# A change to a kernel

A Trainium2 kernel in Tile for eight cores. Each change is traced through the code before it is run; then its result is given, and at the end why.

## The inputs

From the reference program:

~~~python
D_MODEL = 1024
BATCH = 1
SEQ = 512
DEPTH = 1
SSM_HEADS = 16
SSM_HEAD_DIM = 64
SSM_WIDTH = SSM_HEADS * SSM_HEAD_DIM
SSM_GROUPS = 2
SSM_STATE = 128
SSM_CONV = 4
SSM_CHUNK = 256
SSM_CONV_WIDTH = SSM_WIDTH + 2 * SSM_GROUPS * SSM_STATE
MLA_HEADS = 8
MLA_Q_RANK = 384
MLA_KV_RANK = 256
MLA_NOPE_DIM = 128
MLA_ROPE_DIM = 64
MLA_V_DIM = 128
MLA_WIDTH = MLA_HEADS * MLA_V_DIM
MIX_WIDTH = SSM_WIDTH + MLA_WIDTH
ATTN_BLOCK = 128
ROPE_THETA = 10000.0
IN_SPLITS = (SSM_WIDTH, SSM_CONV_WIDTH, SSM_HEADS, MLA_Q_RANK, MLA_KV_RANK, MLA_ROPE_DIM)
IN_WIDTH = sum(IN_SPLITS)
PEER_HEADS = 8
PEER_N_KEYS = 128
PEER_N_EXPERTS = PEER_N_KEYS ** 2
PEER_HALF_DIM = 128
PEER_TOPK = 16
PEER_TOKEN_BLOCK = 128
DEEPNORM_ALPHA = (2.0 * DEPTH) ** 0.25
DEEPNORM_BETA = (8.0 * DEPTH) ** -0.25
NORM_EPS = 1e-5
kernel_name = 'hybrid_ssd_mla_peer_block'
~~~

The reference program's inputs, by name, type and shape, before any split over the cores:

~~~text
x: bfloat16 [1, 512, 1024]
ln_in_g: bfloat16 [1024]
ln_in_b: bfloat16 [1024]
w_in: bfloat16 [1, 1024, 3280]
conv_w: bfloat16 [1, 4, 1536]
conv_b: bfloat16 [1, 1536]
dt_bias: bfloat16 [1, 16]
a_log: bfloat16 [1, 16]
d_skip: bfloat16 [1, 16]
ssm_norm_g: bfloat16 [1, 1024]
q_norm_g: bfloat16 [1, 384]
w_q_b: bfloat16 [1, 384, 1536]
kv_norm_g: bfloat16 [1, 256]
w_kv_b: bfloat16 [1, 256, 2048]
w_out: bfloat16 [1, 2048, 1024]
ln_mix_g: bfloat16 [1, 1024]
ln_mix_b: bfloat16 [1, 1024]
w_query: bfloat16 [1, 1024, 2048]
sub_keys: bfloat16 [1, 8, 2, 128, 128]
u_table: bfloat16 [1, 16384, 1024]
v_table: bfloat16 [1, 16384, 1024]
ln_ffn_g: bfloat16 [1, 1024]
ln_ffn_b: bfloat16 [1, 1024]
~~~

## The kernel

This version passes the check below. Parts that the changes do not touch are left out, as marked.

~~~python
import numpy as np
from concourse import mybir
import concourse.bass as bass
AL = mybir.AluOpType
AF = mybir.ActivationFunctionType
F32, F16, BF, I32 = mybir.dt.float32, mybir.dt.float16, mybir.dt.bfloat16, mybir.dt.int32
X = mybir.AxisListType.X
G8 = [list(range(8))]
ALPHA = 2.0 ** 0.25
EPS = 1e-5
def input_shard_spec():
    ax = ("core_a", "core_b", "hbm")
    return {
        "x": (None, ax, None), "u_table": (None, ax, None), "v_table": (None, ax, None),
        "w_q_b": (None, None, ax), "w_kv_b": (None, None, ax),
        "a_log": (None, ax), "d_skip": (None, ax),
        "w_query": (None, None, ax), "sub_keys": (None, ax, None, None, None),
    }
def tables():
    import ml_dtypes
    f16 = np.zeros((128, 520), np.float16)
    p = np.arange(128)[:, None]
# ... lines 23 to 32 left out
    half = 32
# ... lines 34 to 50 left out
def kernel(tc, ins, outs):
    nc = tc.nc
    V_, S_, T_, P_ = nc.vector, nc.scalar, nc.tensor, nc.gpsimd
    i_ = {k: ins[k] for k in ins}
    tsel, t16, t32, tcs, tit, tbf = tables()
    dsel = nc.inline_tensor(tsel, "csel")
    dbf = nc.inline_tensor(tbf, "cbf")
    d16, d32 = nc.inline_tensor(t16, "c16"), nc.inline_tensor(t32, "c32")
    dcs, dit = nc.inline_tensor(tcs, "ccs"), nc.inline_tensor(tit, "cit")
    pid = nc.partition_id()
    grp = pid // 4
    with tc.sbuf_pool(name="big", bufs=1) as pool, tc.sbuf_pool(name="sm", bufs=1) as sm, \
            tc.psum_pool(name="ps", bufs=1) as psp:
        def T(name, shape, dt, off):
            return pool.tile(shape, dt, name=name, offset=off)
        def ps(shape=(128, 512), dt=F32, tag="m"):
            return psp.tile(list(shape), dt, name="ps_" + tag, tag=tag, bufs={"m": 4, "pj": 3, "s": 1}[tag])
        xt = T("xt", [64, 1024], BF, 40960)
        ht = T("ht", [64, 1024], F16, 43008)
        hx = [T(f"hx{h}", [128, 8, 256], F16, 57344 + 4096 * h) for h in range(2)]
        wm = T("wm", [128, 8, 512], BF, 65536)
        wl = T("wl", [128, 8, 720], BF, 73728)
        UT = T("UT", [128, 16, 8, 128], BF, 0)
        Wo = T("Wo", [128, 16, 1024], BF, 86016)
        C0 = 118784
        c16 = sm.tile([128, 520], F16, name="c16t")
        c32 = sm.tile([128, 256], F32, name="c32t")
        rows = sm.tile([13, 128], BF, name="rows")
        rowc = sm.tile([12, 128], BF, name="rowc")
        cbr = sm.tile([1, 384], BF, name="cbr")
        half = sm.tile([1, 512], BF, name="half")
        rowa = sm.tile([16, 128], BF, name="rowa")
        rowb = sm.tile([16, 128], BF, name="rowb")
        hd = sm.tile([80, 4], BF, name="hd")
        selt = sm.tile([128, 66], F16, name="selt")
        skn = sm.tile([128, 2, 128], BF, name="skn")
        subkT = sm.tile([128, 256], BF, name="subkT")
        Wq = T("Wq", [128, 8, 256], BF, 78848)
        cbf = sm.tile([128, 512], BF, name="cbft")
        lnt = [sm.tile([128, 256], BF, name=f"ln{b}") for b in range(2)]
        wqb = T("wqb", [128, 3, 256], BF, 32768)
        wkb = T("wkb", [128, 2, 256], BF, 34304)
        cst = T("cst", [128, 512], F16, 35328)
        cso = sm.tile([128, 64], F16, name="cso")
        idb = sm.tile([128, 128], BF, name="idb")
        S_.dma_start(out=c16[:, 0:128], in_=d16[:, 0:128])
        w_in = i_["w_in"][0].rearrange("(k p) n -> p k n", p=128)
        nc.sync.dma_start(out=xt[:], in_=i_["x"][0])
        nc.sync.dma_start(out=rowa[0:8, :], in_=i_["ln_in_g"].rearrange("(k p) -> k p", p=128))
        S_.dma_start(out=rowa[8:16, :], in_=i_["ln_in_b"].rearrange("(k p) -> k p", p=128))
        nc.sync.dma_start(out=wl[:, :, 0:400], in_=w_in[:, :, 2560:2960])
        nc.sync.dma_start(out=wl[:, :, 400:720], in_=w_in[:, :, 2960:3280])
        S_.preload_act_table_set("natural_log_exp_and_others")
        P_.dma_start(out=rows[0:3, :], in_=i_["q_norm_g"].rearrange("o (k p) -> (o k) p", p=128))
        P_.dma_start(out=rows[3:5, :], in_=i_["kv_norm_g"].rearrange("o (k p) -> (o k) p", p=128))
        P_.dma_start(out=hd[64:80, 0:1], in_=i_["dt_bias"].rearrange("o h -> h o"))
        P_.dma_start(out=hd[0:2, 2:3], in_=i_["d_skip"].rearrange("o h -> h o"))
        aex = sm.tile([2, 1], F32, name="aex")
        P_.dma_start(out=hd[0:2, 1:2], in_=i_["a_log"].rearrange("o h -> h o"))
        nc.sync.dma_start(out=cbf[:, 128:512], in_=dbf[:, 128:512])
        nc.sync.dma_start(out=c16[:, 128:520], in_=d16[:, 128:520])
        nc.sync.dma_start(out=rows[5:13, :], in_=i_["ssm_norm_g"].rearrange("o (k p) -> (o k) p", p=128))
        def load_wm(j, o):
            nc.sync.dma_start(out=wm[:, :, j * 128:(j + 1) * 128], in_=w_in[:, :, bass.ds(o, 128)])
        load_wm(0, pid * 128 + 1024)
        nc.sync.dma_start(out=cso[:], in_=dcs[:, bass.ds(pid * 64, 64)])
        cw, cb = i_["conv_w"][0], i_["conv_b"]
        wq_ = i_["w_q_b"][0].rearrange("(k p) n -> p k n", p=128)
        wo = i_["w_out"][0].rearrange("(k p) n -> p k n", p=128)
        u = i_["u_table"][0].rearrange("(n p) (k e) -> p n k e", p=128, e=128)
        def gate(dst, src):
            P_.tensor_copy(dst, src)
        def load_2(src):
            gate(wm[0:1, 0, 128:129], src[:, 0:1])
            gate(rowc[0:1, 0:1], src[:, 0:1])
            load_wm(1, grp * 128 + 2048)
            for j, o in enumerate([pid * 128, grp * 128 + 1024, grp * 128 + 1280]):
                nc.sync.dma_start(out=rowc[4 * j:4 * j + 4, :], in_=cw[:, bass.ds(o, 128)])
                nc.sync.dma_start(out=cbr[:, j * 128:(j + 1) * 128], in_=cb[:, bass.ds(o, 128)])
            nc.sync.dma_start(out=selt[:], in_=dsel[:, bass.ds(pid * 66, 66)])
        def load_3(src):
            gate(wqb[0:1, 0, 0:1], src)
            gate(wkb[0:1, 0, 0:1], src)
            gate(cst[0:1, 0:1], src)
            gate(wm[0:1, 0, 384:385], src)
            gate(wm[0:1, 0, 256:257], src)
            load_wm(2, grp * 128 + 2304)
            nc.sync.dma_start(out=wqb[:, :, 0:192], in_=wq_)
            nc.sync.dma_start(out=wkb[:], in_=i_["w_kv_b"][0].rearrange("(k p) n -> p k n", p=128))
            nc.sync.dma_start(out=cst[:], in_=dcs[:, :])
            load_wm(3, pid * 128)
        def load_4(src):
            gate(Wo[0:1, 0:16:4, 0:1], src.unsqueeze(2))
            for h in (0, 1, 2, 3):
                nc.sync.dma_start(out=Wo[:, 4 * h:4 * h + 4, :], in_=wo[:, 4 * h:4 * h + 4, :])
            for j, n in enumerate(["ln_mix_g", "ln_mix_b"]):
                nc.sync.dma_start(out=rowb[8 * j:8 * j + 8, :], in_=i_[n].rearrange("o (k p) -> (o k) p", p=128))
        def load_5():
            for b, n in enumerate("gb"):
                for q in range(4):
                    nc.sync.dma_start(out=lnt[b][q * 32:(q + 1) * 32, :],
                                      in_=i_[f"ln_ffn_{n}"][0, q * 256:(q + 1) * 256].partition_broadcast(32))
        def load_u(ks, src=None):
            if src is not None:
                V_.tensor_copy(UT[0:1, 2 * ks[0]:2 * ks[-1] + 1:2, 0, 0:1], src.unsqueeze(2))
            for i in ks:
                nc.sync.dma_start(out=UT[:, 2 * i:2 * i + 2], in_=u[:, 2 * i:2 * i + 2])
        id16, mask01 = c16[:, 0:128], c16[:, 128:256]
        idbf, onesbf, mnb = idb[:], cbf[:, 128:256], cbf[:, 256:384]
        pav, iot = c32[:, 0:128], c32[:, 128:256].bitcast(I32)
        selB, s4, selh = c16[0:66, 256:512], c16[0:66, 512:516], cbf[0:2, 384:512]
        NOS = mybir.DependencyInfo(mybir.DependencyClass.NoSync, mybir.DependencyReason.DATA)
        def table_after(name, *insts):
            t = S_.preload_act_table_set(name)
            for inst in insts:
                tc.add_manual_dep(t.ins, inst.ins.name, NOS, reason="table set")
        eps = sm.tile([128, 4], F32, name="eps")
# ... lines 168 to 170 left out
        V_.memset(eps[:, 3:4], 0.5)
        def rsq_pool(dst, var):
            P_.tensor_scalar(out=dst, in0=var, scalar1=EPS, scalar2=None, op0=AL.add)
            P_.tensor_tensor(out=dst, in0=dst, in1=eps[:, 2:3], op=AL.pow)
        def rsq_act(dst, var, scale=1.0):
            S_.activation(dst, var, AF.Ln, bias=eps[:, 0:1], scale=scale)
            S_.activation(dst, dst, AF.Exp, scale=-0.5)
        def exch(pairs, kind):
            with tc.collective(replica_groups=G8, shared_outs=[d[:] for d, _, _ in pairs], sems=1) as cc:
                inc = 0
                for d, s, pat in pairs:
                    inc += cc.remote_dma_broadcast_einops(d[:], s, remote_sem=cc.sems[0], **{kind: pat})
                cc.wait_inc(cc.sems[0], inc, acquire=[d[:] for d, _, _ in pairs])
        def exch2(pairs, kind):
            with tc.collective(replica_groups=G8, shared_outs=[d[:] for d, _, _ in pairs], sems=len(pairs)) as cc:
                incs = [cc.remote_dma_broadcast_einops(d[:], a, remote_sem=cc.sems[n], **{kind: pat})
                        for n, (d, a, pat) in enumerate(pairs)]
                for n, (d, a, pat) in enumerate(pairs):
                    cc.wait_inc(cc.sems[n], incs[n], acquire=[d[:]])
# ... lines 190 to 192 left out
        warm = T("warm", [128, 512], F16, L1)
# ... lines 194 to 196 left out
        st = sm.tile([64, 2, 6], F32, name="st")
        mv = sm.tile([64, 4], F32, name="mv")
        hdf = sm.tile([80, 4], F32, name="hdf")
        aneg = sm.tile([2, 1], F32, name="aneg")
        hTo = sm.tile([128, 8, 64], F16, name="hTo")
# ... lines 202 to 208 left out
        qp = T("qp", [128, 512], F16, L1 + 1024)
# ... lines 210 to 213 left out
        dv, dm = [T(n, [2, 512], F32, D0 + 2048 * i) for i, n in enumerate(["dv", "dm"])]
        acu = T("acu", [2, 512], F32, D0 + 7168)
        dec = T("dec", [128, 2, 1280], F16, A0 + 4096)
        M = T("M", [128, 2, 1280], F16, A0 + 9216)
# ... lines 218 to 222 left out
        PT = T("PT", [128, 4, 512], F16, A0)
# ... lines 224 to 226 left out
        vec = sm.tile([128, 13], F32, name="vec")
        vecc = sm.tile([128, 12], F32, name="vecc")
        veca = sm.tile([128, 16], F32, name="veca")
        vecb = sm.tile([128, 16], F32, name="vecb")
        gbm = sm.tile([128, 2, 8, 64], F16, name="gbm")
        gS = sm.tile([128, 8, 64], F16, name="gS")
        ho = sm.tile([128, 8, 64], F16, name="ho")
        acT = sm.tile([128, 20], F32, name="acT")
        nac = sm.tile([128, 8], F32, name="nac")
        stat = sm.tile([128, 4, 4], F32, name="stat")
        SC = 192.0 ** -0.5
# ... lines 238 to 240 left out
        def proj(w, m=128):
            o = ps((m, 512), tag="pj")
            for k in range(8):
                T_.matmul(o[:], w(k), hk(k), start=(k == 0), stop=(k == 7))
            return o
        def rope(o, dst, tmp, cs):
            V_.tensor_tensor(out=tmp[:, 0, :], in0=o[0:64, :], in1=cs[0:64, :], op=AL.mult)
            V_.tensor_tensor(out=tmp[:, 1, :], in0=o[64:128, :], in1=cs[64:128, :], op=AL.mult)
            V_.tensor_tensor(out=dst[0:64, :], in0=tmp[:, 0, :], in1=tmp[:, 1, :], op=AL.add)
        ET = mybir.EngineType
        with tc.manual_schedule(engines={ET.PE, ET.DVE, ET.Activation, ET.SP}):
            wps = ps(tag="s")
            for i in range(11):
                T_.matmul(wps[:], warm[:, 0:128], warm[:], start=True, stop=True)
            for b in range(2):
                V_.bn_stats(st[:, b, :], xt[:, b * 512:(b + 1) * 512])
            V_.bn_aggr(mv[:, 0:2], st[:])
            S_.activation(mv[:, 2:3], mv[:, 1:2], AF.Ln, bias=eps[0:64, 0:1])
            S_.activation(mv[:, 2:3], mv[:, 2:3], AF.Exp, scale=-0.5)
            for b in range(2):
                V_.tensor_scalar(out=ht[:, b * 512:(b + 1) * 512], in0=xt[:, b * 512:(b + 1) * 512], scalar1=mv[:, 0:1],
                                 scalar2=mv[:, 2:3], op0=AL.subtract, op1=AL.mult)
            V_.tensor_copy(idb[:], id16)
            pt = [ps((128, 256), F16) for h in range(2)]
            for k in range(8):
                T_.transpose(pt[k // 4][:, (k % 4) * 64:(k % 4 + 1) * 64], ht[:, k * 128:(k + 1) * 128], id16[0:64, 0:64])
            rbf = ps((128, 16), BF)
            T_.transpose(rbf[:], rowa[:], idbf[0:16, 0:16])
            V_.tensor_copy(veca[:], rbf[:])
            for k in range(8):
                if k < 4:
                    V_.tensor_scalar(out=hTo[:, k, :], in0=pt[0][:, k * 64:(k + 1) * 64], scalar1=veca[:, k:k + 1],
                                     scalar2=veca[:, 8 + k:9 + k], op0=AL.mult, op1=AL.add)
                else:
                    S_.activation(hTo[:, k, :], pt[1][:, (k - 4) * 64:(k - 3) * 64], AF.Identity, bias=veca[:, 8 + k:9 + k],
                                  scale=veca[:, k:k + 1])
            exch2([(hx[h], hTo[:, 4 * h:4 * h + 4].rearrange("p d t -> p (d t)"), "R p f -> S p R f") for h in range(2)],
                  "repeat")
            load_2(hTo[0:1, 4, 0:3])
            V_.memset(lo[64:128, 5, :], 0.0)
            V_.memset(half[:], 0.5)
            V_.memset(ah[:], 0.0)
            V_.memset(qp[64:128, :], 0.0)
            V_.memset(dm[:], 1.0)
            pl, pk, pt5 = ps((128, 3, 64)), ps((128, 2, 64)), ps((128, 64), tag="pj")
            for (c, r0, m) in ((656, 0, 64), (0, 64, 16)):
                for k in range(8):
                    T_.matmul(pt5[r0:r0 + m, :], wl[:, k, c:c + m], hTo[:, k, :], start=(k == 0), stop=(k == 7))
            for j in range(5):
                for k in range(8):
                    T_.matmul((pl[:, j, :] if j < 3 else pk[:, j - 3, :]), wl[:, k, 16 + j * 128:144 + j * 128], hTo[:, k, :], start=(k == 0), stop=(k == 7))
            V_.tensor_copy(hdf[64:80, 0:1], hd[64:80, 0:1])
            D_ = slice(64, 80)
            V_.tensor_scalar(out=dq[0][D_], in0=pt5[D_, :], scalar1=hdf[D_, 0:1], scalar2=None, op0=AL.add)
            S_.activation(dq[1][D_], dq[0][D_], AF.Abs)
            V_.tensor_tensor(out=kt[:, 0, :], in0=pt5[0:64, :], in1=cso[0:64, :], op=AL.mult)
            V_.tensor_tensor(out=kt[0:32, 1, :], in0=pt5[32:64, :], in1=cso[96:128, :], op=AL.mult)
            V_.tensor_tensor(out=kt[32:64, 1, :], in0=pt5[0:32, :], in1=cso[64:96, :], op=AL.mult)
            V_.tensor_tensor(out=lo[0:64, 5, :], in0=kt[:, 0, :], in1=kt[:, 1, :], op=AL.subtract)
            rbf = ps((128, 13), BF)
# ... lines 301 to 324 left out
            conv, act = [], []
            def conv_in(j, cp):
                o = proj(lambda k: wm[:, k, j * 128:(j + 1) * 128])
                uu = T(f"u{j}", [128, 528], F16, C0 + j * 1056)
                V_.memset(uu[:, 0:3], 0.0)
                cp(uu[:, 3:515], o[:])
                conv.append(uu)
            def conv_out(j, tag="pj"):
                o = ps(tag=tag)
                for t in range(4):
                    T_.matmul(o[:], diag[:, j * 4 + t, :], conv[j][:, t:t + 512], start=(t == 0), stop=False)
                T_.matmul(o[:], cbr[:, j * 128:(j + 1) * 128], half[:], start=False, stop=True)
                a = T(f"cv{j}", [128, 512], F16, C0 + 6272 + 1024 * j)
                S_.activation(th[j][:], o[:], AF.Tanh)
                act.append(a)
                return lambda: V_.scalar_tensor_tensor(out=a[:], in0=th[j][:], scalar=1.0, in1=o[:], op0=AL.add, op1=AL.mult)
            conv_in(0, V_.tensor_copy)
            V_.tensor_scalar(out=ho[:], in0=hTo[:], scalar1=ALPHA, scalar2=None, op0=AL.mult)
            V_.tensor_scalar(out=gS[:], in0=vec[:, 5:13].unsqueeze(2).to_broadcast([128, 8, 64]), scalar1=0.5, scalar2=None, op0=AL.mult)
            rbf = ps((128, 12), BF)
            T_.transpose(rbf[:], rowc[:], idbf[0:12, 0:12])
            V_.tensor_scalar(out=vecc[:], in0=rbf[:], scalar1=0.5, scalar2=None, op0=AL.mult)
            for j in range(12):
                V_.tensor_scalar(out=diag[:, j, :], in0=id16, scalar1=vecc[:, j:j + 1], scalar2=None, op0=AL.mult)
            conv_in(1, S_.copy)
            silu0 = conv_out(0)
            pd = ps((66, 512))
            T_.matmul(pd[:], selt[:], lk(5), start=True, stop=True)
            silu0()
            V_.tensor_tensor_scan(acu[:], dm[:], pd[0:2, :], 0.0, AL.mult, AL.add)
            V_.tensor_copy(wqb[:, :, 192:224], wqb[:, :, 160:192])
            V_.tensor_copy(wqb[:, :, 224:256], wqb[:, :, 128:160])
            V_.tensor_scalar(out=ah[0:2, :], in0=acu[:], scalar1=aex[:], scalar2=None, op0=AL.mult)
            V_.scalar_tensor_tensor(out=ah[32:34, :], in0=acu[:], scalar=aex[:], in1=ah[0:2, :], op0=AL.mult, op1=AL.subtract)
            S_.copy(ah[64:66, :], pd[64:66, :])
            conv_in(2, S_.copy)
            okn = ps()
            for k in range(2):
                T_.matmul(okn[:], wkb[:, k, 0:128], lk(3 + k), start=(k == 0), stop=(k == 1))
            S_.copy(kn[:], okn[:])
            oq = ps()
# ... lines 366 to 381 left out
            def seg_in(e, js, tag):
                o = ps(tag=tag)
                c = 0
                for j in js:
                    w = 512 - 128 * j
                    T_.matmul(o[:, c:c + w], selB[:, e * 128:(e + 1) * 128], ah[:, j * 128:512], start=True, stop=False,
                              skip_group_check=True)
                    T_.matmul(o[:, c:c + 128], mnb, idbf, start=False, stop=True, skip_group_check=True)
                    seg[e, j] = o[:, c:c + w]
                    c += w
            def decay(e, j):
                w = 512 - 128 * j
                S_.activation(dec[:, e, off[j]:off[j] + w], seg[e, j], AF.Exp, bias=nac[:, 2 * j + e:2 * j + e + 1])
            sco = {}
            def scores(i, tag):
                w = 128 * (i + 1)
                o = sco[i] = ps(tag=tag)
                sl = slice(i * 128, (i + 1) * 128)
                T_.matmul(o[:, 0:w], qn[:, sl], kn[:, 0:w], start=True, stop=False)
                T_.matmul(o[:, i * 128:w], idbf, mnb, start=False, stop=True, skip_group_check=True)
                T_.matmul(o[:, 0:w], qp[:, sl], lg[:, 0:2 * i + 2, 320:384], start=False, stop=True)
                V_.tensor_reduce(out=stat[:, i, 0:1], in_=o[:, 0:w], axis=X, op=AL.max)
                V_.tensor_scalar(out=stat[:, i, 1:2], in0=stat[:, i, 0:1], scalar1=-SC, scalar2=None, op0=AL.mult)
            def softmax(i):
                w = 128 * (i + 1)
                S_.activation(Pm[:, i, 0:w], sco[i][:, 0:w], AF.Exp, bias=stat[:, i, 1:2], scale=SC, accum_out=stat[:, i, 2:3])
            def normal(i):
                w = 128 * (i + 1)
                V_.reciprocal(stat[:, i, 3:4], stat[:, i, 2:3])
                V_.tensor_scalar(out=Pm[:, i, 0:w], in0=Pm[:, i, 0:w], scalar1=stat[:, i, 3:4], scalar2=None, op0=AL.mult)
            def cbm(js, tag):
                o = ps(tag=tag)
                c = 0
                for j in js:
                    w = 512 - 128 * j
                    T_.matmul(o[:, c:c + w], BT[:, j * 128:(j + 1) * 128], CT[:, j * 128:512], start=True, stop=True,
                              skip_group_check=True)
                    c += w
                return o[:, 0:c]
            def mul(e, a, src):
                b = a + src.shape[-1]
                V_.tensor_tensor(out=M[:, e, a:b], in0=dec[:, e, a:b], in1=src, op=AL.mult)
# ... lines 424 to 441 left out
            ov = ps(tag="pj")
# ... lines 443 to 448 left out
                o = ps((128, 512), F16, tag="pj")
# ... lines 450 to 454 left out
            xp = ps((128, 512), F16, tag="pj")
# ... lines 456 to 458 left out
            o = ps(tag="pj")
# ... lines 460 to 505 left out
            exch([(rS, yS[:].rearrange("p (s f) -> p s f", s=8), A2A)], "rearrange")
            def u_tr(n, act=None):
                o = ps((128, 8, 128), BF)
                for k in range(8):
                    T_.transpose(o[:, k, :], UT[:, n, k, :], idbf)
                if n % 2 if act is None else act:
                    S_.copy(UT[:, n], o[:])
                else:
                    V_.tensor_copy(UT[:, n], o[:])
# ... lines 515 to 519 left out
            rsb = sm.tile([128, 64], F32, name="rsb")
            st2 = sm.tile([128, 3, 64], F32, name="st2")
            mr = sm.tile([128, 2, 64], F16, name="mr")
            rm = T("rm", [128, 8, 64], F16, 70656)
            pS, pn = [ps(tag="pj"), ps(tag="pj")], ps((128, 64))
            pM = ps(tag="pj")
# ... lines 526 to 556 left out
            V_.tensor_tensor(out=st2[:, 0, :], in0=mr[:, 0, :], in1=mr[:, 0, :], op=AL.mult)
            V_.scalar_tensor_tensor(out=st2[:, 1, :], in0=pm[:, 64:128], scalar=1.0 / 1024, in1=st2[:, 0, :], op0=AL.mult, op1=AL.subtract)
            S_.activation(st2[:, 2, :], st2[:, 1, :], AF.Ln, bias=eps[:, 0:1])
            S_.activation(mr[:, 1, :], st2[:, 2, :], AF.Exp, scale=-0.5)
            V_.tensor_tensor(out=r16[:], in0=r16[:], in1=bc(mr[:, 0, :], 8), op=AL.subtract)
            V_.tensor_tensor(out=r16[:], in0=r16[:], in1=gbm[:, 0], op=AL.mult)
            xa = [T(f"xa{h}", [128, 8, 256], F16, 32768 + 4096 * h) for h in range(2)]
            for h in hs:
                V_.tensor_tensor(out=x2T[:, h], in0=r16[:, h], in1=bc(mr[:, 1, :], 4), op=AL.mult)
                V_.tensor_tensor(out=x2T[:, h], in0=x2T[:, h], in1=gbm[:, 1, h], op=AL.add)
            exch2([(xa[h], x2T[:, 4 * h:4 * h + 4].rearrange("p d t -> p (d t)"), "R p f -> S p R f") for h in range(2)], "repeat")
            S_.preload_act_table_set("gelu_and_others")
            Vx = T("Vx", [128, 16, 1024], BF, C0)
            V_.tensor_copy(Vx[0:1, 0:16:4, 0:1], x2T[0:1, 4, 0:4].unsqueeze(2))
            V_.tensor_copy(UT[0:1, 10:15:2, 0, 0:1], x2T[0:1, 4, 0:3].unsqueeze(2))
            for n in range(4, 10):
                u_tr(n)
            x2 = sm.tile([128, 512], F16, name="x2")
            o = ps((128, 512), F16)
            for d in range(8):
                for h in range(2):
                    c = h * 256 + (d % 2) * 128
                    T_.transpose(o[(d // 2) * 32:(d // 2 + 1) * 32, c:c + 128], x2T[:, d, h * 32:(h + 1) * 32], id16)
            S_.copy(x2[:], o[:])
            wps = ps(tag="s")
            for i in range(4):
                T_.matmul(wps[:], UT[:, i, 0, :], UT[:, i, 0:4, :], start=True, stop=True)
        with tc.manual_schedule(engines={ET.PE, ET.SP}):
            xk = lambda k: xa[k // 4][:, :, (k % 4) * 64:(k % 4 + 1) * 64]
            v = i_["v_table"][0].rearrange("(n p) d -> p n d", p=128)
            E0 = C0 + 49152
            iot16 = T("iot16", [128, 128, 16], F16, E0)
            load_u((5, 6, 7))
            nc.sync.dma_start(out=iot16[:], in_=dit[:, :].rearrange("p (n t) -> p n t", t=16))
            for h in range(4):
                nc.sync.dma_start(out=Vx[:, h * 4:(h + 1) * 4, :], in_=v[:, h * 4:(h + 1) * 4, :])
            load_5()
            o = ps((128, 256), BF)
            for h in range(2):
                T_.transpose(o[:, h * 128:(h + 1) * 128], skn[:, h, :], idbf)
            V_.tensor_copy(subkT[:], o[:])
            hg = T("hg", [128, 16, 512], F16, C0 + 32768)
            xc = lambda k: xa[k // 4][:, :, (k % 4) * 64:(k % 4 + 1) * 64].rearrange("p r (c t) -> p c r t", c=4)
            gelu = []
            def u_mm(i):
                o = ps(tag="pj")
                for k in range(8):
                    T_.matmul(o[:], UT[:, i, k, :], xc(k), start=(k == 0), stop=(k == 7))
                gelu.append(S_.activation(hg[:, i, :], o[:], AF.Gelu))
# ... lines 606 to 614 left out
            for a in range(2):
                o = ps()
                for ii in range(2):
                    i = 2 * a + ii
                    for h in range(2):
                        T_.matmul(o[:, (2 * ii + h) * 128:(2 * ii + h + 1) * 128], qT[:, h, i * 128:(i + 1) * 128],
                                  subkT[:, h * 128:(h + 1) * 128], start=True, stop=True)
                V_.scalar_tensor_tensor(out=pk0[:, a * 4:(a + 1) * 4, :].bitcast(I32),
                                        in0=o[:].bitcast(I32).rearrange("p (a b) -> p a b", b=128), scalar=~0x7F,
                                        in1=iot.unsqueeze(1).to_broadcast([128, 4, 128]),
                                        op0=AL.bitwise_and, op1=AL.bitwise_or)
            for i in range(5):
                u_mm(i)
                u_tr(10 + i, True)
            u_tr(15, True)
            for g in range(8):
                d = t16_[:, g // 2, g % 2, :]
                V_.max(d[:, 0:8], pk0[:, g, :])
# ... lines 633 to 636 left out
            nm = sm.tile([128, 4, 2, 1], F32, name="nm")
            V_.tensor_scalar(out=tv[:].bitcast(I32), in0=t16_[:].bitcast(I32), scalar1=~0x7F, scalar2=None, op0=AL.bitwise_and)
            V_.tensor_scalar(out=ti[:, :, 0, :], in0=t16_[:, :, 0, :].bitcast(I32), scalar1=0x7F, scalar2=7,
                             op0=AL.bitwise_and, op1=AL.logical_shift_left)
            V_.tensor_scalar(out=ti[:, :, 1, :], in0=t16_[:, :, 1, :].bitcast(I32), scalar1=0x7F, scalar2=None, op0=AL.bitwise_and)
            V_.tensor_copy(nm[:, :, 0, :], tv[:, :, 0, 0:1])
            V_.tensor_scalar(out=nm[:, :, 1, :], in0=tv[:, :, 1, 0:1], scalar1=1.0, scalar2=None, op0=AL.add)
            V_.tensor_tensor(out=tv[:], in0=tv[:], in1=nm[:].to_broadcast([128, 4, 2, 16]), op=AL.subtract)
            NCD = 54
# ... lines 646 to 672 left out
            sme = sm.tile([128, 4, 2], F32, name="sme")
# ... lines 674 to 695 left out
            pg = [sm.tile([128, 64], F16, name=f"pg{c}") for c in range(4)]
            exch([(pg[c], pks[c * 32:c * 32 + 16, :, :], "R k S f -> S (R k) f") for c in range(4)], "rearrange")
            AI = T("AI", [128, 4, 128, 16], F16, 86016)
            BJ = T("BJ", [128, 4, 128, 16], F16, 102400)
# ... lines 700 to 702 left out
            AS = T("AS", [128, 8, 16], F16, 73728)
            AR = T("AR", [128, 16, 16], F16, 73984)
            U_AT = [(5, 6, 7, 8), (9, 10), (11, 12), (13,)]
            for c in range(4):
                bc = lambda z, n: z[:, c * 16:(c + 1) * 16].unsqueeze(1).to_broadcast([128, n, 16])
                V_.tensor_tensor(out=BJ[:, c], in0=iot16[:], in1=bc(pg[1], 128), op=AL.is_equal)
                V_.tensor_tensor(out=AS[:], in0=iot16[:, 0:8, :], in1=bc(pg[3], 8), op=AL.is_equal)
                V_.tensor_tensor(out=AR[:], in0=iot16[:, 0:16, :], in1=bc(pg[0], 16), op=AL.is_equal)
                V_.tensor_tensor(out=AR[:], in0=AR[:], in1=bc(pg[2], 16), op=AL.mult)
                V_.tensor_tensor(out=AI[:, c].rearrange("p (s r) t -> p s r t", s=8), in0=AS[:].unsqueeze(2).to_broadcast([128, 8, 16, 16]),
                                 in1=AR[:].unsqueeze(1).to_broadcast([128, 8, 16, 16]), op=AL.mult)
                for i in U_AT[c]:
                    u_mm(i)
                for b in range(4):
                    o = ps()
                    for t in range(4):
                        T_.matmul(o[:, t * 128:(t + 1) * 128], BJ[:, c, :, b * 4 + t], AI[:, c, :, b * 4 + t], start=True, stop=True)
                    dst, src = Gs[c][:, :, :, b * 4:b * 4 + 4], o[:].rearrange("p (t s i) -> p s i t", t=4, s=8)
                    if (c, b) in ((2, 3), (3, 0), (3, 2)):
                        V_.tensor_copy(dst, src)
                    else:
                        S_.copy(dst, src)
                with tc.collective(replica_groups=G8, shared_outs=[Gr[c]], sems=1) as cc:
                    inc = cc.remote_dma_broadcast_einops(Gr[c].rearrange("p s i t -> p s (i t)"),
                                                         Gs[c][:].rearrange("p s i t -> p s (i t)"),
                                                         remote_sem=cc.sems[0], rearrange=A2A)
                    cc.wait_inc(cc.sems[0], inc, acquire=[Gr[c]])
            for i in range(14, 16):
                u_mm(i)
            w4 = lambda i, a, b: (hg[:, i, a * 128:b * 128].rearrange("p (q t) -> p q t", t=16),
                                  GrA[:, a:b, :, i, :].rearrange("p c r t -> p (c r) t"))
            for a, b, i0, i1 in ((0, 2, 0, 16), (2, 4, 0, 16)):
                for i in range(i0, i1):
                    h3, g3 = w4(i, a, b)
                    V_.tensor_tensor(out=h3, in0=h3, in1=g3, op=AL.mult)
            table_after("natural_log_exp_and_others", *gelu)
            vs = T("vs", [128, 2, 4, 8, 2, 32], F16, 73728)
            vr = [[T(f"vr{h}{q}", [128, 8, 2, 32], F16, E0 + 4096 + 1024 * (4 * h + q)) for q in range(4)] for h in range(2)]
            fins, r3, ob, oa = [], [], [], []
            for h in range(2):
                r3.append(T(f"rr{h}", [128, 256], F32, 86016 + 1024 * h))
                ob.append(T(f"ob{h}", [128, 256], BF, 88064 + 512 * h))
                oa.append(T(f"oa{h}", [128, 8, 256], BF, 32768 + 4096 * h))
            def vpart(h, q):
                for e in range(2):
                    d = 2 * q + e
                    o = ps((128, 256), tag="pj")
                    for i in range(16):
                        T_.matmul(o[:], Vx[:, i, d * 128:(d + 1) * 128], hg[:, i, h * 256:(h + 1) * 256], start=(i == 0), stop=(i == 15))
                    S_.copy(vs[:, h, q, :, e, :].rearrange("p r (c t) -> p c r t", c=2), o[:].rearrange("p (c r t) -> p c r t", c=2, r=8))
                exch([(vr[h][q], vs[:, h, q], "R p S e f -> S p R e f")], "rearrange")
            def vsum(h, q):
                if q == 0:
                    fins.append(ps((128, 256), F16, tag="m"))
                a = vr[h][q]
                for w in (4, 2, 1):
                    V_.tensor_tensor(out=a[:, 0:w], in0=a[:, 0:w], in1=a[:, w:2 * w], op=AL.add)
                for e in range(2):
                    T_.transpose(fins[h][q * 32:(q + 1) * 32, e * 128:(e + 1) * 128], a[:, 0, e, :], id16)
            out = outs[0][0].rearrange("(r t) d -> t r d", r=8)
            def final(h):
                m2 = sm.tile([128, 2], F32, name=f"m2{h}")
                q2 = sm.tile([128, 4], F32, name=f"q2{h}")
                st3 = sm.tile([128, 6], F32, name=f"st3{h}")
                V_.scalar_tensor_tensor(out=r3[h][:], in0=x2[:, h * 256:(h + 1) * 256], scalar=ALPHA, in1=fins[h][:], op0=AL.mult, op1=AL.add)
                V_.bn_stats(st3[:], r3[h][:])
                V_.bn_aggr(m2[:], st3[:])
                V_.scalar_tensor_tensor(out=m2[:, 1:2], in0=m2[:, 0:1], scalar=m2[:, 0:1], in1=m2[:, 1:2], op0=AL.mult, op1=AL.add)
                o = ps((128, 2), tag="s")
                T_.matmul(o[:], pav, m2[:], start=True, stop=True)
                V_.tensor_copy(q2[:, 0:2], o[:])
                V_.tensor_tensor(out=q2[:, 2:3], in0=q2[:, 0:1], in1=q2[:, 0:1], op=AL.mult)
                V_.tensor_tensor(out=q2[:, 1:2], in0=q2[:, 1:2], in1=q2[:, 2:3], op=AL.subtract)
                rsq_act(q2[:, 3:4], q2[:, 1:2])
                V_.scalar_tensor_tensor(out=r3[h][:], in0=r3[h][:], scalar=q2[:, 0:1], in1=lnt[0][:], op0=AL.subtract, op1=AL.mult)
                V_.scalar_tensor_tensor(out=ob[h][:], in0=r3[h][:], scalar=q2[:, 3:4], in1=lnt[1][:], op0=AL.mult, op1=AL.add)
                exch([(oa[h], ob[h][:], "R p f -> S p R f")], "repeat")
                for q in range(4):
                    (nc.sync, S_)[q % 2].dma_start(out=out[h * 32:(h + 1) * 32, :, q * 256:(q + 1) * 256],
                                                   in_=oa[h][q * 32:(q + 1) * 32, :, :])
        with tc.manual_schedule(engines={ET.PE, ET.DVE, ET.Activation, ET.SP}):
            vpart(0, 0)
            for q in range(1, 4):
                vpart(0, q)
                vsum(0, q - 1)
            vpart(1, 0)
            vsum(0, 3)
            vpart(1, 1)
            vsum(1, 0)
            final(0)
            for q in range(2, 4):
                vpart(1, q)
                vsum(1, q - 1)
            vsum(1, 3)
            final(1)
~~~

## The check

Each version is built for the chip and then run in the instruction-level simulator with its race detector on. The run must end, and the outputs must be finite and agree with the reference within bounds. A version can fail by a data race, a semaphore race, a deadlock, NaN or inf, wrong values, a read of memory that it has not written, or a refusal by the build. The simulator fills memory that was never written with NaN and refuses most reads of bytes that still belong to an earlier tile. Tile gives a tile its slot at its first write; tiles of one tag take their slots in the order in which the code first writes them, while other ready work may be reordered; a deadlock over slots is found when the kernel is built.

## Change 1, to the kernel above

~~~diff
--- before.py
+++ after.py
@@ -86,7 +86,8 @@
         skn = sm.tile([128, 2, 128], BF, name="skn")
         subkT = sm.tile([128, 256], BF, name="subkT")
         Wq = T("Wq", [128, 8, 256], BF, 78848)
-        cbf = sm.tile([128, 512], BF, name="cbft")
+        cbf = sm.tile([128, 256], BF, name="cbft")
+        ones = sm.tile([128, 128], BF, name="ones")
         lnt = [sm.tile([128, 256], BF, name=f"ln{b}") for b in range(2)]
         wqb = T("wqb", [128, 3, 256], BF, 32768)
         wkb = T("wkb", [128, 2, 256], BF, 34304)
@@ -96,8 +97,8 @@
         S_.dma_start(out=c16[:, 0:128], in_=d16[:, 0:128])
         w_in = i_["w_in"][0].rearrange("(k p) n -> p k n", p=128)
         nc.sync.dma_start(out=xt[:], in_=i_["x"][0])
-        nc.sync.dma_start(out=rowa[0:8, :], in_=i_["ln_in_g"].rearrange("(k p) -> k p", p=128))
-        S_.dma_start(out=rowa[8:16, :], in_=i_["ln_in_b"].rearrange("(k p) -> k p", p=128))
+        S_.dma_start(out=rowa[0:8, :], in_=i_["ln_in_g"].rearrange("(k p) -> k p", p=128))
+        P_.dma_start(out=rowa[8:16, :], in_=i_["ln_in_b"].rearrange("(k p) -> k p", p=128))
         nc.sync.dma_start(out=wl[:, :, 0:400], in_=w_in[:, :, 2560:2960])
         nc.sync.dma_start(out=wl[:, :, 400:720], in_=w_in[:, :, 2960:3280])
         S_.preload_act_table_set("natural_log_exp_and_others")
@@ -107,32 +108,27 @@
         P_.dma_start(out=hd[0:2, 2:3], in_=i_["d_skip"].rearrange("o h -> h o"))
         aex = sm.tile([2, 1], F32, name="aex")
         P_.dma_start(out=hd[0:2, 1:2], in_=i_["a_log"].rearrange("o h -> h o"))
-        nc.sync.dma_start(out=cbf[:, 128:512], in_=dbf[:, 128:512])
-        nc.sync.dma_start(out=c16[:, 128:520], in_=d16[:, 128:520])
-        nc.sync.dma_start(out=rows[5:13, :], in_=i_["ssm_norm_g"].rearrange("o (k p) -> (o k) p", p=128))
+        P_.dma_start(out=rows[5:13, :], in_=i_["ssm_norm_g"].rearrange("o (k p) -> (o k) p", p=128))
         def load_wm(j, o):
             nc.sync.dma_start(out=wm[:, :, j * 128:(j + 1) * 128], in_=w_in[:, :, bass.ds(o, 128)])
+        nc.sync.dma_start(out=cso[:], in_=dcs[:, bass.ds(pid * 64, 64)])
         load_wm(0, pid * 128 + 1024)
-        nc.sync.dma_start(out=cso[:], in_=dcs[:, bass.ds(pid * 64, 64)])
         cw, cb = i_["conv_w"][0], i_["conv_b"]
         wq_ = i_["w_q_b"][0].rearrange("(k p) n -> p k n", p=128)
         wo = i_["w_out"][0].rearrange("(k p) n -> p k n", p=128)
         u = i_["u_table"][0].rearrange("(n p) (k e) -> p n k e", p=128, e=128)
         def gate(dst, src):
-            P_.tensor_copy(dst, src)
+            V_.tensor_copy(dst, src)
         def load_2(src):
             gate(wm[0:1, 0, 128:129], src[:, 0:1])
-            gate(rowc[0:1, 0:1], src[:, 0:1])
             load_wm(1, grp * 128 + 2048)
             for j, o in enumerate([pid * 128, grp * 128 + 1024, grp * 128 + 1280]):
                 nc.sync.dma_start(out=rowc[4 * j:4 * j + 4, :], in_=cw[:, bass.ds(o, 128)])
                 nc.sync.dma_start(out=cbr[:, j * 128:(j + 1) * 128], in_=cb[:, bass.ds(o, 128)])
             nc.sync.dma_start(out=selt[:], in_=dsel[:, bass.ds(pid * 66, 66)])
+            nc.sync.dma_start(out=c16[:, 128:520], in_=d16[:, 128:520])
+            nc.sync.dma_start(out=cbf[:], in_=dbf[:, 256:512])
         def load_3(src):
-            gate(wqb[0:1, 0, 0:1], src)
-            gate(wkb[0:1, 0, 0:1], src)
-            gate(cst[0:1, 0:1], src)
-            gate(wm[0:1, 0, 384:385], src)
             gate(wm[0:1, 0, 256:257], src)
             load_wm(2, grp * 128 + 2304)
             nc.sync.dma_start(out=wqb[:, :, 0:192], in_=wq_)
@@ -140,7 +136,6 @@
             nc.sync.dma_start(out=cst[:], in_=dcs[:, :])
             load_wm(3, pid * 128)
         def load_4(src):
-            gate(Wo[0:1, 0:16:4, 0:1], src.unsqueeze(2))
             for h in (0, 1, 2, 3):
                 nc.sync.dma_start(out=Wo[:, 4 * h:4 * h + 4, :], in_=wo[:, 4 * h:4 * h + 4, :])
             for j, n in enumerate(["ln_mix_g", "ln_mix_b"]):
@@ -156,9 +151,9 @@
             for i in ks:
                 nc.sync.dma_start(out=UT[:, 2 * i:2 * i + 2], in_=u[:, 2 * i:2 * i + 2])
         id16, mask01 = c16[:, 0:128], c16[:, 128:256]
-        idbf, onesbf, mnb = idb[:], cbf[:, 128:256], cbf[:, 256:384]
+        idbf, onesbf, mnb = idb[:], ones[:], cbf[:, 0:128]
         pav, iot = c32[:, 0:128], c32[:, 128:256].bitcast(I32)
-        selB, s4, selh = c16[0:66, 256:512], c16[0:66, 512:516], cbf[0:2, 384:512]
+        selB, s4, selh = c16[0:66, 256:512], c16[0:66, 512:516], cbf[0:2, 128:256]
         NOS = mybir.DependencyInfo(mybir.DependencyClass.NoSync, mybir.DependencyReason.DATA)
         def table_after(name, *insts):
             t = S_.preload_act_table_set(name)
@@ -252,21 +247,26 @@
             wps = ps(tag="s")
             for i in range(11):
                 T_.matmul(wps[:], warm[:, 0:128], warm[:], start=True, stop=True)
+                if i == 7:
+                    rbf = ps((128, 16), BF)
+                    T_.transpose(rbf[:], rowa[:], idbf[0:16, 0:16])
+            V_.memset(half[:], 0.5)
+            V_.memset(ones[:], 1.0)
+            V_.memset(qp[64:128, :], 0.0)
+            V_.memset(dm[:], 1.0)
             for b in range(2):
                 V_.bn_stats(st[:, b, :], xt[:, b * 512:(b + 1) * 512])
             V_.bn_aggr(mv[:, 0:2], st[:])
+            V_.tensor_copy(idb[:], id16)
+            V_.tensor_copy(veca[:], rbf[:])
             S_.activation(mv[:, 2:3], mv[:, 1:2], AF.Ln, bias=eps[0:64, 0:1])
             S_.activation(mv[:, 2:3], mv[:, 2:3], AF.Exp, scale=-0.5)
             for b in range(2):
                 V_.tensor_scalar(out=ht[:, b * 512:(b + 1) * 512], in0=xt[:, b * 512:(b + 1) * 512], scalar1=mv[:, 0:1],
                                  scalar2=mv[:, 2:3], op0=AL.subtract, op1=AL.mult)
-            V_.tensor_copy(idb[:], id16)
             pt = [ps((128, 256), F16) for h in range(2)]
             for k in range(8):
                 T_.transpose(pt[k // 4][:, (k % 4) * 64:(k % 4 + 1) * 64], ht[:, k * 128:(k + 1) * 128], id16[0:64, 0:64])
-            rbf = ps((128, 16), BF)
-            T_.transpose(rbf[:], rowa[:], idbf[0:16, 0:16])
-            V_.tensor_copy(veca[:], rbf[:])
             for k in range(8):
                 if k < 4:
                     V_.tensor_scalar(out=hTo[:, k, :], in0=pt[0][:, k * 64:(k + 1) * 64], scalar1=veca[:, k:k + 1],
@@ -278,10 +278,7 @@
                   "repeat")
             load_2(hTo[0:1, 4, 0:3])
             V_.memset(lo[64:128, 5, :], 0.0)
-            V_.memset(half[:], 0.5)
             V_.memset(ah[:], 0.0)
-            V_.memset(qp[64:128, :], 0.0)
-            V_.memset(dm[:], 1.0)
             pl, pk, pt5 = ps((128, 3, 64)), ps((128, 2, 64)), ps((128, 64), tag="pj")
             for (c, r0, m) in ((656, 0, 64), (0, 64, 16)):
                 for k in range(8):
@@ -339,6 +336,7 @@
                 act.append(a)
                 return lambda: V_.scalar_tensor_tensor(out=a[:], in0=th[j][:], scalar=1.0, in1=o[:], op0=AL.add, op1=AL.mult)
             conv_in(0, V_.tensor_copy)
+            conv_in(1, S_.copy)
             V_.tensor_scalar(out=ho[:], in0=hTo[:], scalar1=ALPHA, scalar2=None, op0=AL.mult)
             V_.tensor_scalar(out=gS[:], in0=vec[:, 5:13].unsqueeze(2).to_broadcast([128, 8, 64]), scalar1=0.5, scalar2=None, op0=AL.mult)
             rbf = ps((128, 12), BF)
@@ -346,7 +344,6 @@
             V_.tensor_scalar(out=vecc[:], in0=rbf[:], scalar1=0.5, scalar2=None, op0=AL.mult)
             for j in range(12):
                 V_.tensor_scalar(out=diag[:, j, :], in0=id16, scalar1=vecc[:, j:j + 1], scalar2=None, op0=AL.mult)
-            conv_in(1, S_.copy)
             silu0 = conv_out(0)
             pd = ps((66, 512))
             T_.matmul(pd[:], selt[:], lk(5), start=True, stop=True)
@@ -569,18 +566,18 @@
             Vx = T("Vx", [128, 16, 1024], BF, C0)
             V_.tensor_copy(Vx[0:1, 0:16:4, 0:1], x2T[0:1, 4, 0:4].unsqueeze(2))
             V_.tensor_copy(UT[0:1, 10:15:2, 0, 0:1], x2T[0:1, 4, 0:3].unsqueeze(2))
-            for n in range(4, 10):
+            for n in range(4, 7):
                 u_tr(n)
-            x2 = sm.tile([128, 512], F16, name="x2")
-            o = ps((128, 512), F16)
+            x2 = sm.tile([128, 256], F16, name="x2")
+            x2a = sm.tile([128, 8, 32], F16, name="x2a")
+            V_.tensor_scalar(out=x2a[:], in0=x2T[:, :, 32:64], scalar1=ALPHA, scalar2=None, op0=AL.mult)
+            o = ps((128, 256), F16, tag="s")
             for d in range(8):
-                for h in range(2):
-                    c = h * 256 + (d % 2) * 128
-                    T_.transpose(o[(d // 2) * 32:(d // 2 + 1) * 32, c:c + 128], x2T[:, d, h * 32:(h + 1) * 32], id16)
-            S_.copy(x2[:], o[:])
-            wps = ps(tag="s")
-            for i in range(4):
-                T_.matmul(wps[:], UT[:, i, 0, :], UT[:, i, 0:4, :], start=True, stop=True)
+                T_.transpose(o[(d // 2) * 32:(d // 2 + 1) * 32, (d % 2) * 128:(d % 2 + 1) * 128], x2T[:, d, 0:32], id16)
+            V_.tensor_copy(x2[:], o[:])
+            wps = ps(tag="pj")
+            for i in range(6):
+                T_.matmul(wps[:], UT[:, i % 4, 0, :], UT[:, i % 4, 0:4, :], start=True, stop=True)
         with tc.manual_schedule(engines={ET.PE, ET.SP}):
             xk = lambda k: xa[k // 4][:, :, (k % 4) * 64:(k % 4 + 1) * 64]
             v = i_["v_table"][0].rearrange("(n p) d -> p n d", p=128)
@@ -625,8 +622,7 @@
                                         op0=AL.bitwise_and, op1=AL.bitwise_or)
             for i in range(5):
                 u_mm(i)
-                u_tr(10 + i, True)
-            u_tr(15, True)
+                u_tr(7 + i, True)
             for g in range(8):
                 d = t16_[:, g // 2, g % 2, :]
                 V_.max(d[:, 0:8], pk0[:, g, :])
@@ -713,6 +709,8 @@
                                  in1=AR[:].unsqueeze(1).to_broadcast([128, 8, 16, 16]), op=AL.mult)
                 for i in U_AT[c]:
                     u_mm(i)
+                    if i + 7 < 16:
+                        u_tr(i + 7, True)
                 for b in range(4):
                     o = ps()
                     for t in range(4):
@@ -737,44 +735,56 @@
                     V_.tensor_tensor(out=h3, in0=h3, in1=g3, op=AL.mult)
             table_after("natural_log_exp_and_others", *gelu)
             vs = T("vs", [128, 2, 4, 8, 2, 32], F16, 73728)
-            vr = [[T(f"vr{h}{q}", [128, 8, 2, 32], F16, E0 + 4096 + 1024 * (4 * h + q)) for q in range(4)] for h in range(2)]
-            fins, r3, ob, oa = [], [], [], []
+            vr = [[T(f"vr{h}{q}", [128, 8, 2, 32], F16, E0 + 4096 + 1024 * (4 * h + q)) for q in range(4 - h)] for h in range(2)]
+            vl = [T(f"vl{e}", [128, 8, 32], F16, E0 + 11264 + 512 * e) for e in range(2)]
+            ws = T("ws", [128, 2, 8, 32], F16, 81920)
+            r3, ob, oa = [], [], []
             for h in range(2):
                 r3.append(T(f"rr{h}", [128, 256], F32, 86016 + 1024 * h))
                 ob.append(T(f"ob{h}", [128, 256], BF, 88064 + 512 * h))
                 oa.append(T(f"oa{h}", [128, 8, 256], BF, 32768 + 4096 * h))
+            fins = []
+            def vmm(h, d, dst):
+                o = ps((128, 256), tag="pj")
+                for i in range(16):
+                    T_.matmul(o[:], Vx[:, i, d * 128:(d + 1) * 128], hg[:, i, h * 256:(h + 1) * 256], start=(i == 0), stop=(i == 15))
+                S_.copy(dst.rearrange("p r (c t) -> p c r t", c=2), o[:].rearrange("p (c r t) -> p c r t", c=2, r=8))
             def vpart(h, q):
                 for e in range(2):
-                    d = 2 * q + e
-                    o = ps((128, 256), tag="pj")
-                    for i in range(16):
-                        T_.matmul(o[:], Vx[:, i, d * 128:(d + 1) * 128], hg[:, i, h * 256:(h + 1) * 256], start=(i == 0), stop=(i == 15))
-                    S_.copy(vs[:, h, q, :, e, :].rearrange("p r (c t) -> p c r t", c=2), o[:].rearrange("p (c r t) -> p c r t", c=2, r=8))
+                    vmm(h, 2 * q + e, vs[:, h, q, :, e, :])
                 exch([(vr[h][q], vs[:, h, q], "R p S e f -> S p R e f")], "rearrange")
+            def vlast(e):
+                vmm(1, 6 + e, ws[:, e])
+                exch([(vl[e], ws[:, e], A2A)], "rearrange")
+            def fin(h, d):
+                return fins[h][(d // 2) * 32:(d // 2 + 1) * 32, (d % 2) * 128:(d % 2 + 1) * 128]
             def vsum(h, q):
                 if q == 0:
-                    fins.append(ps((128, 256), F16, tag="m"))
+                    fins.append(ps((128, 256), F32, tag="m"))
                 a = vr[h][q]
                 for w in (4, 2, 1):
                     V_.tensor_tensor(out=a[:, 0:w], in0=a[:, 0:w], in1=a[:, w:2 * w], op=AL.add)
                 for e in range(2):
-                    T_.transpose(fins[h][q * 32:(q + 1) * 32, e * 128:(e + 1) * 128], a[:, 0, e, :], id16)
+                    T_.matmul(fin(h, 2 * q + e), a[:, 0, e, :], id16, start=True, stop=(h == 0), skip_group_check=True)
             out = outs[0][0].rearrange("(r t) d -> t r d", r=8)
             def final(h):
                 m2 = sm.tile([128, 2], F32, name=f"m2{h}")
                 q2 = sm.tile([128, 4], F32, name=f"q2{h}")
                 st3 = sm.tile([128, 6], F32, name=f"st3{h}")
-                V_.scalar_tensor_tensor(out=r3[h][:], in0=x2[:, h * 256:(h + 1) * 256], scalar=ALPHA, in1=fins[h][:], op0=AL.mult, op1=AL.add)
-                V_.bn_stats(st3[:], r3[h][:])
+                if h == 0:
+                    V_.scalar_tensor_tensor(out=r3[h][:], in0=x2[:], scalar=ALPHA, in1=fins[h][:], op0=AL.mult, op1=AL.add)
+                    r = r3[h]
+                else:
+                    r = fins[h]
+                V_.bn_stats(st3[:], r[:])
                 V_.bn_aggr(m2[:], st3[:])
                 V_.scalar_tensor_tensor(out=m2[:, 1:2], in0=m2[:, 0:1], scalar=m2[:, 0:1], in1=m2[:, 1:2], op0=AL.mult, op1=AL.add)
                 o = ps((128, 2), tag="s")
                 T_.matmul(o[:], pav, m2[:], start=True, stop=True)
                 V_.tensor_copy(q2[:, 0:2], o[:])
-                V_.tensor_tensor(out=q2[:, 2:3], in0=q2[:, 0:1], in1=q2[:, 0:1], op=AL.mult)
-                V_.tensor_tensor(out=q2[:, 1:2], in0=q2[:, 1:2], in1=q2[:, 2:3], op=AL.subtract)
-                rsq_act(q2[:, 3:4], q2[:, 1:2])
-                V_.scalar_tensor_tensor(out=r3[h][:], in0=r3[h][:], scalar=q2[:, 0:1], in1=lnt[0][:], op0=AL.subtract, op1=AL.mult)
+                V_.scalar_tensor_tensor(out=q2[:, 2:3], in0=q2[:, 0:1], scalar=q2[:, 0:1], in1=q2[:, 1:2], op0=AL.mult, op1=AL.subtract)
+                rsq_act(q2[:, 3:4], q2[:, 2:3], -1.0)
+                V_.scalar_tensor_tensor(out=r3[h][:], in0=r[:], scalar=q2[:, 0:1], in1=lnt[0][:], op0=AL.subtract, op1=AL.mult)
                 V_.scalar_tensor_tensor(out=ob[h][:], in0=r3[h][:], scalar=q2[:, 3:4], in1=lnt[1][:], op0=AL.mult, op1=AL.add)
                 exch([(oa[h], ob[h][:], "R p f -> S p R f")], "repeat")
                 for q in range(4):
@@ -790,8 +800,17 @@
             vpart(1, 1)
             vsum(1, 0)
             final(0)
-            for q in range(2, 4):
-                vpart(1, q)
-                vsum(1, q - 1)
-            vsum(1, 3)
+            vpart(1, 2)
+            vsum(1, 1)
+            vlast(0)
+            vlast(1)
+            vsum(1, 2)
+            for d in range(8):
+                T_.matmul(fin(1, d), x2a[:, d, :], id16, start=(d > 5), stop=(d < 6), skip_group_check=True)
+            for e in range(2):
+                a = vl[e]
+                for w in (4, 2):
+                    V_.tensor_tensor(out=a[:, 0:w], in0=a[:, 0:w], in1=a[:, w:2 * w], op=AL.add)
+                for w in range(2):
+                    T_.matmul(fin(1, 6 + e), a[:, w, :], id16, start=False, stop=(w == 1), skip_group_check=True)
             final(1)
~~~

### Trace

1. The hunks in order.
- `cbf` shrinks to 256 columns; `ones` [128,128] BF is new.
- The `rowa` loads move to the ACT and Pool queues.
- `rows[5:13]` moves to Pool; `cso` goes before `load_wm(0)`; the `c16`/`cbf` constant loads move into `load_2`.
- `gate` goes to VectorE; gates on `rowc`, `wqb`, `wkb`, `cst`, `wm` slot 3 and `Wo` go.
- `onesbf`, `mnb`, `selh` are re-sliced.
- The `rbf` transpose moves into the warm-up loop at `i == 7`; memsets move up; the `idb` and `veca` copies move before the Ln.
- `conv_in(1)` moves up.
- `u_tr` is spread out (4-6, then 7-11, then 12-15).
- `x2` becomes [128,256]; `x2a` is new; the filler `wps` moves to tag `pj`.
- The tail gets `vl`, `ws`, `vmm`, `vlast`, `fin`; `fins` becomes F32 and is accumulated in PSUM; the variance sign flips.

2. Constants: is each slice the same data? `cbf[:]` loads `dbf[:, 256:512]`, so `cbf[:, 0:128]` is old 256:384 and `cbf[0:2, 128:256]` is old 384:512. `ones` is filled by `V_.memset(ones[:], 1.0)` early in the first manual block. The contents of `tables` are left out, but the name `onesbf` matches the fill. The slices close.

3. The `rbf` transpose. The moved lines are:
`if i == 7: rbf = ps((128, 16), BF); T_.transpose(rbf[:], rowa[:], idbf[0:16, 0:16])`.
`idbf` is `idb[:]`, and `idb = sm.tile([128, 128], BF, name="idb")` is a bare allocation. Who writes `idb` before trip 7?
Trips 0 to 6 issue only warm matmuls into `wps`, trip 7 issues one more and then the transpose. The printed write is `V_.tensor_copy(idb[:], id16)`, and it comes after the whole loop, after four memsets, two `bn_stats` and `bn_aggr`.

4. Could the dependency still put the copy first? Tile derives dependencies from the trace, in which a read followed by a write is write-after-read. The copy on VectorE is therefore made to wait for the transpose, the reverse of what is needed. Both PE and DVE are in `manual_schedule`, so no reordering within either engine changes this. There is no cycle: PE waits for `rowa` only, then DVE copies `idb`, then `veca`.
In the old text the copy stood before the transpose, so the read found its data. Some lines before the block (168 to 170, 190 to 196, 202 to 240) are left out; the diff touches none of them, and a write of `idb` there would make the printed copy redundant. On the printed lines, the 16 by 16 corner of `idb` is read while never written, and `idb` has no slot from a first write yet. Transposing against it would also make `veca`, then `hTo`, wrong. This is a read of unwritten memory on every schedule.

5. The other early moves. `rbf`, `pt[0]`, `pt[1]` and `pl` take the four `m` slots; `pk` takes `rbf`'s slot after `veca` is copied, which comes earlier on DVE. `dm`, `qp`, `half` are written earlier than before and read later. `c16[:, 0:128]` has its own load for `id16`. These close.

6. Are gates needed for correctness? They write elements that the following DMAs overwrite, so they shape time only. `gate` on VectorE with `wm[0:1, 0, 256:257]` uses SBUF operands, legal. Closes.

7. `u_tr` order. `u_mm(i)` must follow `u_tr(i)`. The first loop: i=0 transposes 7, i=2 transposes 9, i=4 transposes 11. With `U_AT`, 5, 6, 7, 8 give 12, 13, 14, 15; 9 gives 16, skipped. `u_mm(5)` uses block 5 from `u_tr(4..6)`; `u_mm(12)` and `u_mm(15)` come after their transposes. `load_u((5, 6, 7))` precedes all blocks 10 to 15. Closes.

8. Tail addresses. `vr` for h=1 now ends at E0+4096+1024*6+1024 = E0+11264, where `vl0` starts; each `vl` is 8*32*2 = 512 bytes, ending at E0+12288, the old end. `vs` is 2*4*8*2*32*2 = 8192 bytes, so it ends at 81920, where `ws` (1024 bytes) starts. Whatever else lived at 81920 lies partly in left-out lines, so that overlap is not judged. `vsum(1, 2)` reads `vr[1][2]`, which exists.

9. Variance. The new line gives q2[2] = mean*mean - E[x²], the negative variance; `rsq_act(..., -1.0)` restores the sign before adding eps. Closes.

10. PSUM accumulation in `fins[1]`. The tile is [128,256] F32, 1 KiB, in one bank. In `vsum(1, 0)`: e=0 writes partitions 0-31, columns 0-127 with `start=True`; e=1 writes partitions 0-31, columns 128-255 with `start=True`. Does the second start disturb the first? The Trainium skill (PSUM) says a `first_mm` matmul clears the written-bits of the whole 2 KiB bank on the quadrants it writes, keeping data. So e=1 clears the bits of columns 0-127.
Later `T_.matmul(fin(1, d), x2a[:, d, :], id16, start=(d > 5), ...)` for d=0 has start False and finds its bits clear, so it overwrites the FFN sum with `x2a` alone. d=1 finds its bits set and adds. The middle case d=4 (partitions 64-95, columns 0-127) overwrites likewise; d=5 adds.

11. The last quadrant. d=6 starts, then d=7 starts in the same quadrant 96-127 and clears d=6's bits. The first `vl0` matmul (w=0, start False) overwrites the residual in columns 0-127; w=1 then adds. For e=1 the bits are set, so both add. Thus d=0, 2, 4 lose the FFN sum and d=6 loses the residual: finite wrong values for the second half of the tokens, were execution to get that far. `skip_group_check=True` silences a check, not the bits.
For h=0 nothing is added on top of the starts, so the cleared bits cost nothing; `fins[0]` data stay.

12. Remaining operands. `bn_stats(st3[:], r[:])` with r in PSUM is one PSUM input on VectorE, legal. The x2 transposes give fp16 in tag `s`, one bank, unit step and even count. `x2a` is written by VectorE before its late reads. The `scalar_tensor_tensor` on `r[:]` takes one PSUM tensor and SBUF otherwise. These close.

13. Weighing. Two faults hold on every schedule. The earliest is the warm-up transpose at `i == 7` reading `idb` before its only printed write, near the start of the kernel. The PSUM start flags in the tail would give wrong values later and would still fail the check if an unseen line wrote `idb`. The forecast is failure first by a read of memory that was never written.

Verdict before the run: it reads memory that it has not written, or goes out of bounds (chance of passing: 2 in 100).

### Result

The version read memory that it had not written, or went out of bounds.

~~~text
concourse.bass_interp.WorkerFailure: Worker process crashed during simulation: 1 (exit code 1), 2 (exit code 1), 3 (exit code 1), 4 (exit code 1), 5 (exit code 1), 6 (exit code 1), 8 (exit code 1)
Worker 1 raised RuntimeError: Attempt to read data for sbuf tensor idb_139 (id: 35) accessed memory that's uninitialized
(The other workers' errors are in this exception's `raised`, and on stderr.)
~~~

## Trying a fix

Step 3 found it: `idb_139` is `idb`, read at `i == 7`, before `V_.tensor_copy(idb[:], id16)`; worker 1 reports it, and 1 to 6 and 8 crashed. The copy must precede the loop. Steps 10 and 11's cleared bits in `fins[1]` need each slice's sum finished before its neighbour starts.

~~~diff
--- before.py
+++ after.py
@@ -246,4 +246,5 @@
         with tc.manual_schedule(engines={ET.PE, ET.DVE, ET.Activation, ET.SP}):
             wps = ps(tag="s")
+            V_.tensor_copy(idb[:], id16)
             for i in range(11):
                 T_.matmul(wps[:], warm[:, 0:128], warm[:], start=True, stop=True)
@@ -258,5 +259,4 @@
                 V_.bn_stats(st[:, b, :], xt[:, b * 512:(b + 1) * 512])
             V_.bn_aggr(mv[:, 0:2], st[:])
-            V_.tensor_copy(idb[:], id16)
             V_.tensor_copy(veca[:], rbf[:])
             S_.activation(mv[:, 2:3], mv[:, 1:2], AF.Ln, bias=eps[0:64, 0:1])
@@ -767,4 +767,6 @@
                 for e in range(2):
                     T_.matmul(fin(h, 2 * q + e), a[:, 0, e, :], id16, start=True, stop=(h == 0), skip_group_check=True)
+                    if h == 1:
+                        T_.matmul(fin(h, 2 * q + e), x2a[:, 2 * q + e, :], id16, start=False, stop=True, skip_group_check=True)
             out = outs[0][0].rearrange("(r t) d -> t r d", r=8)
             def final(h):
@@ -806,10 +808,9 @@
             vlast(1)
             vsum(1, 2)
-            for d in range(8):
-                T_.matmul(fin(1, d), x2a[:, d, :], id16, start=(d > 5), stop=(d < 6), skip_group_check=True)
             for e in range(2):
                 a = vl[e]
                 for w in (4, 2):
                     V_.tensor_tensor(out=a[:, 0:w], in0=a[:, 0:w], in1=a[:, w:2 * w], op=AL.add)
+                T_.matmul(fin(1, 6 + e), x2a[:, 6 + e, :], id16, start=True, stop=False, skip_group_check=True)
                 for w in range(2):
                     T_.matmul(fin(1, 6 + e), a[:, w, :], id16, start=False, stop=(w == 1), skip_group_check=True)
~~~

The copy needs only `c16[:, 0:128]`, so the transpose waits for it and no cycle forms with `veca`. In `fins[1]` each of the eight slices now starts once and ends before the next start clears its bits; the matmul count stays the same and no space is added. The main risk is a further fault hidden by the early crash, such as an overlap in left-out offsets for the earlier `dm` and `qp` memsets. Chance of passing: 77 in 100.

The patched version passed the check.

The run confirms that the patched version passes; it was not run on a chip. The patch cures the fault. "The copy must precede the loop" is too strong: it must precede the transpose at `i == 7`. Placed ahead of the four memsets in VectorE's order, it makes them stand behind the wait for `c16[:, 0:128]`, which the fault does not require. That the cleared bits "need each slice's sum finished before its neighbour starts" is also too strong: the slices of a quadrant use disjoint columns, so a start flag only on the first matmul issued in each quadrant would serve as well. The hunks for `fins[1]` were not tested alone, so that run does not prove them needed.

## Why change 1 failed

The rule that decides the case comes from the check's text: a version can fail by a read of memory that it has not written, here the transpose's read of its identity tile `idb`. Before the change, the code had the copy into `idb` ahead of the transpose, so Tile made the transpose wait for it.

A chip would be harmed (not run): it would transpose `rowa` against whatever lay in SBUF, and `veca`, which scales and shifts `hTo`, would be wrong.

The trace in hindsight. The forecast was right. Steps 3 and 4 decided it. The result settles the doubt of step 4 about left-out lines: none of them wrote `idb` in time. The counts of step 7 stand when recounted. Steps 10 and 11 named a second fault, the start flags in one quadrant; the patched version removes it by finishing the sum of each slice before its neighbour starts, and no run shows that fault's effect. Step 8 left the bytes at 81920 open, because of left-out lines; the patched version keeps that address and passed.

To carry over. When an instruction is moved earlier in a Tile kernel, check that the write of each operand, here an identity tile read through an alias, still precedes it in the code; otherwise the dependency turns into write-after-read and orders nothing useful.
